# Modulated transformer block with Fourier mixing, gated recurrence and product-key experts

A Trainium2 kernel in raw Bass, and a series of changes to it. Each change is traced through the code, then its result is given.

The kernel loads the token tile xs and computes twelve 512-column chunks of modulation rows by multiplying silu(c) with weights streamed through the two-slot w_mod_ring. The first four chunks are stored to mod_dram and read back as columns for the first modulation; the other eight are computed inside the four-group Fourier loop. Normalised tokens are transposed and modulated into hT, feed the Fourier branch and a gated linear recurrence, and are merged and added back to xs. Expert heads then pick product keys, gather rows into a ring and accumulate them in bank[0] and bank[1]. Each engine runs its own instruction stream, and counted semaphores such as mod_rows, w_mod_loaded and acc_done order the streams.

## The inputs

The reference program's inputs, by name, type and shape:

~~~text
x: float32 [1, 1024, 1024]
c: float32 [1, 1024]
ctx: float32 [1, 256, 1024]
c_ctx: float32 [1024]
w_mod: float32 [1, 1024, 6144]
b_mod: float32 [1, 6144]
norm1_g: float32 [1, 1024]
norm2_g: float32 [1, 1024]
w_in: float32 [1, 1024, 4608]
w_fourier: float32 [1, 512, 1024]
conv_w: float32 [1, 4, 1024]
conv_b: float32 [1, 1024]
lru_wa: float32 [1, 2, 8, 128, 128]
lru_ba: float32 [1, 2, 1024]
lru_wx: float32 [1, 2, 8, 128, 128]
lru_bx: float32 [1, 2, 1024]
lru_lambda: float32 [1, 2, 1024]
w_lru_out: float32 [1, 1024, 1024]
w_out: float32 [1, 1024, 1024]
b_out: float32 [1, 1024]
peer_wq: float32 [1, 1024, 2048]
peer_keys: float32 [1, 8, 2, 128, 128]
peer_u: float32 [1, 16384, 1024]
peer_v: float32 [1, 16384, 1024]
final_g: float32 [1024]
~~~

## The kernel

This version passes the check below. Parts that the changes do not touch are left out, as marked.

~~~python
import concourse.bass as bass
from concourse import mybir
from contextlib import ExitStack
def build_block(nc, t_in, mod_dram, x1_dram, out):
    f32, bf16, u32 = mybir.dt.float32, mybir.dt.bfloat16, mybir.dt.uint32
    ALU, ACT, AXX = mybir.AluOpType, mybir.ActivationFunctionType, mybir.AxisListType.X
    ds = bass.ds
    P = 128
    T, D = out.shape
    TC = t_in["ctx"].shape[0]
    KD = D // P
    NT = T // P
    NTC = TC // P
    G = t_in["wf"].shape[2]
    R = t_in["lru_gates"].shape[0]
    TA = TC + T
    H = 512
    NH = T // H
    MC = t_in["w_mod"].shape[0]
    PH = t_in["keys"].shape[1] // 2
    NK = t_in["keys"].shape[2]
    TOPK = 16
    RING = 8
    BATCH = 4
    NB = TOPK // BATCH
    END_AT = 2
    AHEAD = 2
    NF = NT // 2
    ME = 4
    EPS = 1e-6
    LRU_C = 8.0
    NEG = -3.0e38
    WSLOT = 3584
    ZX0, ZY0, ZGA0, ZGB0 = G, G + R, G + 2 * R, G + 2 * R + KD
    ctx = ExitStack()
    with ctx:
        def sb(name, shape, dt=f32):
            return ctx.enter_context(nc.sbuf_tensor(name, shape, dt))
        def sem(name):
            return ctx.enter_context(nc.semaphore(name))
        xs = sb("xs", [P, NT, D])
        lru = sb("lru", [P, 9 * 1288])
        hT = sb("hT", [P, KD, TA])
        ybT = sb("ybT", [P, KD, T])
        yT = sb("yT", [P, G, T])
        wgt = sb("wgt", [P, 2 * WSLOT])
        consts = sb("consts", [P, P + TOPK + 1])
        ident, iota, ones = consts[:, 0:P], consts[:, P:P + TOPK], consts[:, P + TOPK:P + TOPK + 1]
        head_vecs = sb("head_vecs", [P, 12, R])
        c_cols = sb("c_cols", [P, KD, 2])
        c_silu = sb("c_silu", [P, KD, 2])
        mod_cols = sb("mod_cols", [P, 4, KD])
        gain1 = sb("gain1", [P, 2, KD])
        lam = sb("lam", [P, 8, 2 * R])
        ssq = sb("ssq", [P, NT + NTC])
        rstd = sb("rstd", [P, NT + NTC])
        zero = sb("zero", [P, P])
        small = sb("small", [P, 8])
        s_sb = sb("s_sb", [P, 2, NK])
# ... lines 60 to 68 left out
        top_pos = sb("top_pos", [P, TOPK], u32)
        top_ab = sb("top_ab", [P, 2, TOPK], u32)
        top_abf = sb("top_abf", [P, 2, TOPK])
        picked = sb("picked", [P, 2, TOPK])
        top_exp = sb("top_exp", [P, TOPK])
        soft = sb("soft", [P, 4])
        dots = sb("dots", [P, TOPK])
        gact = sb("gact", [P, BATCH])
        wrow = sb("wrow", [P, BATCH])
        diag = sb("diag", [P, BATCH, P])
        idx_stage = sb("idx_stage", [P, TOPK], u32)
        sq_junk = sb("sq_junk", [P, D], bf16)
        pos_row = lru[:, 0:NT * H].rearrange("p (i n) -> p i n", i=NT)
        pos_col = lru[:, 4096:4608]
        dft_mid = lru[0:1, 5632:5632 + H + 1]
        dft_chan = lru[:, 5632 + T:5632 + T + 4 * P]
        dft_fwd, dft_rev = dft_chan[:, 0:2 * P], dft_chan[:, 2 * P:4 * P]
        mod_stage = lru[:, 8192:9216].rearrange("p (b n) -> p b n", b=2)
        mod_sum = lru[:, 9216:10240].rearrange("p (b n) -> p b n", b=2)
        w_mod_ring = ybT[:, :, :].rearrange("p a n -> p (a n)").rearrange("p (b k n) -> p b k n", b=2, k=KD)
        b_mod = [wgt[0:2, u * WSLOT + 3072:(u + 1) * WSLOT] for u in range(2)]
        xhat = yT[:, 0:2, :]
        ctx_raw = yT[:, 2:2 + NTC, :]
        zfT = yT[:, 0:2, :].rearrange("p a n -> p (a n)")[:, 0:T + 1]
        PQ = lru[:, 0:NF * G * 2 * P].rearrange("p (t g n) -> p t g n", t=NF, g=G)
        pq_mid = lru[0:1, 4096:4096 + G * P]
        def wview(u, at, k):
            return wgt[:, u * WSLOT + at:u * WSLOT + at + k * P].rearrange("p (k n) -> p k n", k=k)
        w_a = [wview(u, 0, KD) for u in range(2)]
        w_b = [wview(u, 1024, KD) for u in range(2)]
        w_g = [wview(u, 2048, 4) for u in range(2)]
        w_l = [wview(u, 2048, KD) for u in range(2)]
        w_f = [wview(u, 3072, G) for u in range(2)]
        dft_t = [wgt[:, u * WSLOT + 1024:u * WSLOT + 1024 + 2 * H + 1] for u in range(2)]
        def larr(i):
            return lru[:, i * 1288:i * 1288 + TA]
        zpad = lru[:, 8 * 1288:8 * 1288 + TA + 6]
        ZL = TC + 3
# ... lines 107 to 109 left out
        sig_a, sig_b = lru[:, 8192:9216], lru[:, 9216:10240]
        hT_flat = hT[:, :, :].rearrange("p a n -> p (a n)")
        ybT_flat = ybT[:, :, :].rearrange("p a n -> p (a n)")
        wq_k = [hT_flat[:, k * 2048:(k + 1) * 2048] for k in range(5)] + \
# ... lines 114 to 119 left out
        gates = lru[:, 10240:11264]
        gain2_row, shift2_row, gate2_row, final_row = (yT[:, j, :] for j in range(4))
        h2T = wgt[:, 0:1024].rearrange("p (k n) -> p k n", k=KD)
        h2_next, h2_cur, x1_front, x1_end, acc_sb, norm2_row = (wgt[:, j * D:(j + 1) * D] for j in range(1, 7))
        bank = [ctx.enter_context(nc.psum_tensor(f"bank{i}", [P, H], f32)) for i in range(8)]
        W_LATE = 7
        w_out_k = [wq_k[k][:, D:2 * D] for k in range(5)] + [gate2_row, final_row, h2_cur]
        merged_tile = [lru[:, 8192:8192 + D].rearrange("p (k n) -> p k n", k=KD),
                       wq_k[5][:, D:2 * D].rearrange("p (k n) -> p k n", k=KD)]
        bout_row, gate1_row, mix_tmp = wq_k[6][:, D:2 * D], x1_end, acc_sb
        setup_loaded = sem("setup_loaded")
        x_loaded = sem("x_loaded")
        silu_done = sem("silu_done")
        w_mod_loaded = [sem("w_mod_loaded0"), sem("w_mod_loaded1")]
        b_mod_loaded = [sem("b_mod_loaded0"), sem("b_mod_loaded1")]
        mod_matmul = sem("mod_matmul")
        mod_rows = sem("mod_rows")
        mod_stored = [sem("mod_stored0"), sem("mod_stored1")]
        mod_cols_loaded = sem("mod_cols_loaded")
        pos_added = sem("pos_added")
        pos_row_added = sem("pos_row_added")
        squares = sem("squares")
        means = sem("means")
        roots = sem("roots")
        lam_dve = sem("lam_dve")
        lam_act = sem("lam_act")
        xhat_ready = sem("xhat_ready")
# ... lines 147 to 218 left out
        out_ready = sem("out_ready")
        out_stored = sem("out_stored")
        SETUP = 5
        block = ctx.enter_context(nc.Block())
        @block.sync
        def _(sp):
            sp.dma_start(consts[:, :], t_in["consts"]).then_inc(setup_loaded, 16)
            sp.dma_start(c_cols[:, :, :], t_in["c_cols"]).then_inc(setup_loaded, 16)
            sp.dma_start(head_vecs[:, :, :], t_in["head_vecs"]).then_inc(setup_loaded, 16)
            sp.dma_start(dft_mid, t_in["dft_mid"]).then_inc(setup_loaded, 16)
            sp.dma_start(dft_chan, t_in["dft_chan"]).then_inc(setup_loaded, 16)
            def load_mod(c):
                sp.dma_start(w_mod_ring[:, c % 2], t_in["w_mod"][c]).then_inc(w_mod_loaded[c % 2], 16)
            def load_mod_bias(c):
                sp.dma_start(b_mod[c % 2], t_in["b_mod"][:, c * H:(c + 1) * H].to_broadcast([2, H]))\
                    .then_inc(b_mod_loaded[c % 2], 16)
            for c in range(2):
                load_mod(c)
                load_mod_bias(c)
            xv = t_in["x"].rearrange("(i p) n -> p i n", p=P)
            for j in range(2):
                sp.dma_start(xs[:, 4 * j:4 * j + 4, :], xv[:, 4 * j:4 * j + 4, :]).then_inc(x_loaded, 16)
            sp.dma_start(pos_row, t_in["pos_row"].rearrange("(i p) n -> p i n", p=P)).then_inc(x_loaded, 16)
            sp.dma_start(pos_col, t_in["pos_col"]).then_inc(x_loaded, 16)
            sp.dma_start(ctx_raw, t_in["ctx"].rearrange("(i p) n -> p i n", p=P)).then_inc(x_loaded, 16)
            for c in range(ME):
                sp.wait_ge(mod_rows, c + 1)
                sp.dma_start(mod_dram[:, c * H:(c + 1) * H], mod_stage[0:2, c % 2, :]).then_inc(mod_stored[c % 2], 16)
                load_mod(c + 2)
                load_mod_bias(c + 2)
            for u in range(2):
                sp.wait_ge(mod_stored[u], 16 * (ME // 2))
            for j in range(2):
                for r in range(2):
                    sp.dma_start(mod_cols[:, 2 * j + r, :],
                                 mod_dram[r:r + 1, j * D:(j + 1) * D].rearrange("a (k p) -> p (a k)", p=P),
                                 allow_slow_non_contiguous=True)\
                        .then_inc(mod_cols_loaded, 16)
            for u in range(2):
                sp.dma_start(w_a[u], t_in["w_in"][u]).then_inc(w_loaded[u], 16)
                sp.dma_start(dft_t[u], t_in["dft_time"][u]).then_inc(dft_loaded[u], 16)
            for g in range(G):
                if 0 < g < G - 1:
                    sp.wait_ge(zf_done, g)
                    sp.dma_start(w_a[(g + 1) % 2], t_in["w_in"][g + 1]).then_inc(w_loaded[(g + 1) % 2], 16)
                for u in range(2):
                    c = ME + 2 * g + u
                    if c + 2 < MC:
                        sp.wait_ge(mod_summed, c - ME + 1)
                        load_mod(c + 2)
                for u in range(2):
                    c = ME + 2 * g + u
                    sp.wait_ge(mod_late, c - ME + 1)
                    sp.dma_start(mod_dram[0:1, c * H:(c + 1) * H], mod_stage[0:1, u, :]).then_inc(mod_stored[u], 16)
                    if c + 2 < MC:
                        load_mod_bias(c + 2)
            for t in range(2, NF):
                sp.wait_ge(dft_used, t - 1)
                sp.dma_start(dft_t[t % 2], t_in["dft_time"][t]).then_inc(dft_loaded[t % 2], 16)
            def load_head(r, u):
                for dst, at in ((w_a[u], ZX0), (w_b[u], ZY0)):
                    sp.dma_start(dst, t_in["w_in"][ds(r + at, 1)].rearrange("a p k n -> (a p) k n")).then_inc(w_loaded[u], 16)
            def load_gates(r, u):
                sp.dma_start(w_g[u], t_in["lru_gates"][ds(r, 1)].rearrange("a p k n -> (a p) k n"))\
                    .then_inc(gate_w_loaded[u], 16)
# ... lines 284 to 296 left out
            def load_merge(d, u):
                for dst, src, at in ((w_a[u], "w_in", ZGA0), (w_f[u], "wf", 0), (w_b[u], "w_in", ZGB0), (w_l[u], "wl", 0)):
                    sp.dma_start(dst, t_in[src][ds(d + at, 1)].rearrange("a p k n -> (a p) k n")).then_inc(w_loaded[u], 16)
# ... lines 300 to 307 left out
            for u in range(2):
                sp.wait_ge(mod_stored[u], 16 * (MC // 2))
            def load_w_out(k):
                sp.dma_start(w_out_k[k], t_in["w_out"][k * P:(k + 1) * P, :]).then_inc(w_out_loaded, 16)
            def load_wq(k, a, b, loaded):
                sp.dma_start(wq_k[k][:, a:b], t_in["wq"][k * P:(k + 1) * P, a:b]).then_inc(loaded, 16)
            def load_row(dst, src, loaded):
                sp.dma_start(dst, src.to_broadcast([P, D])).then_inc(loaded, 16)
            sp.wait_ge(yb_done, KD - 1)
            load_w_out(7)
            sp.wait_ge(ya_done, KD)
            for k in (5, 6):
                load_w_out(k)
            load_row(gain2_row, mod_dram[0:1, 4 * D:5 * D], rows_loaded)
            load_row(shift2_row, mod_dram[0:1, 3 * D:4 * D], rows_loaded)
            sp.wait_ge(gb_done, KD)
            for k in range(5):
                load_w_out(k)
            load_row(gate1_row, mod_dram[0:1, 2 * D:3 * D], gate1_loaded)
            sp.wait_ge(yb_done, KD)
            load_row(bout_row, t_in["b_out"], gate1_loaded)
# ... lines 329 to 333 left out
            def store_x1(i):
                sp.wait_ge(x1_ready, i + 3)
                sp.dma_start(x1_dram[i * P:(i + 1) * P, :], xs[:, i, :]).then_inc(x1_stored, 16)
                sp.wait_ge(x1_stored, 16 * (i + 1))
# ... lines 338 to 347 left out
            def store_out(i):
                sp.wait_ge(out_ready, i + 1)
                sp.dma_start(out[ds(i * P, P), :], acc_sb).then_inc(out_stored, 16)
            def fetch_front(i):
                sp.wait_ge(x1_carried, i)
                sp.dma_start(x1_front, x1_dram[ds(i * P, P), :]).then_inc(x1_front_loaded, 16)
# ... lines 354 to 418 left out
        def _(act):
            act.wait_ge(setup_loaded, 16 * SETUP)
            nc.scalar.activation(c_silu[:, :, :], c_cols[:, :, :], ACT.Silu).then_inc(silu_done, 1)
            act.wait_ge(lam_dve, 1)
            nc.scalar.activation(lam[:, 1, :], lam[:, 0, :], ACT.Exp, scale=-1.0).then_inc(lam_act, 1)
# ... lines 424 to 440 left out
            def modulate(t, u, which, col):
                act.wait_ge(x_transposed, t + 1)
                act.nop(nofuse=True)
                for k in range(4):
                    last = nc.scalar.activation(hT[:, k, col], bank[2 * u][:, k * P:(k + 1) * P], ACT.Identity,
                                                scale=gain1[:, which, k:k + 1], bias=mod_cols[:, which, k:k + 1])
                last.then_inc(h_act, 1)
# ... lines 448 to 466 left out
            def copy_zx(r, first=False):
                act.wait_ge(zx_done, r + 1)
                if not first:
                    act.wait_ge(conv_done, r)
                nc.scalar.activation(zpad[:, 1:1 + TC], bank[2][:, 0:TC], ACT.Copy)
                for j in range(NH):
                    last = nc.scalar.activation(zpad[:, ZL + 1 + j * H:ZL + 1 + (j + 1) * H], bank[j][:, :], ACT.Copy)
                last.then_inc(zx_copied, 1)
            def start_conv(r, first=False):
                if not first:
                    act.wait_ge(gx_done, r)
                act.nop(nofuse=True)
                act.drain()
                w0, cb = head_vecs[:, 0, ds(r, 1)], head_vecs[:, 4, ds(r, 1)]
                nc.scalar.activation(xc[:, 0:TC], zpad[:, 0:TC], ACT.Identity, scale=w0, bias=cb)
                nc.scalar.activation(xc[:, TC:TA], zpad[:, ZL:ZL + T], ACT.Identity, scale=w0, bias=cb)\
                    .then_inc(conv_started, 1)
            def gelu_zy(r):
                act.wait_ge(zy_done, r + 1)
                act.nop(nofuse=True)
                yb_r = ybT[:, ds(r, 1), :].rearrange("p a n -> p (a n)")
                for j in range(NH):
                    last = nc.scalar.activation(yb_r[:, j * H:(j + 1) * H], bank[3 + j][:, :], ACT.Gelu_apprx_tanh)
                last.then_inc(zy_read, 1)
            def lru_head(r, more):
# ... lines 492 to 495 left out
                for m, dst in enumerate((rg[0], ig[0], rg[1], ig[1])):
                    for p, (a, b) in enumerate(pieces):
                        act.wait_ge(gate_done, 12 * r + 3 * m + p + 1)
                        act.nop(nofuse=True)
                        nc.scalar.activation(dst[:, a:b], bank[5 + p][:, 0:b - a], ACT.Sigmoid,
                                             bias=head_vecs[:, 5 + m, ds(r, 1)]).then_inc(gate_read, 1)
                if more:
                    start_conv(r + 1)
# ... lines 504 to 534 left out
            def square_front(i):
                act.wait_ge(x1_front_loaded, 16 * (i + 1))
                nc.scalar.activation(sq_junk[:, :], x1_front, ACT.Square, accum_out=small[:, 0:1]).then_inc(sq2_done, 1)
                act.wait_ge(mean2_done, i + 1)
                nc.scalar.activation(small[:, 1:2], small[:, 1:2], ACT.Sqrt).then_inc(root2_done, 1)
            def copy_h2T(i, b0=2):
                act.wait_ge(h2_transposed, i + 2)
                for j in range(2):
                    last = nc.scalar.activation(h2T[:, 4 * j:4 * j + 4, :].rearrange("p k n -> p (k n)"), bank[b0 + j][:, :],
                                                ACT.Copy)
                last.then_inc(h2T_ready, 1)
            def copy_q(f):
                act.wait_ge(q_done, f + 1)
                nc.scalar.activation(q_sb[:, :], bank[4][:, 0:2 * P], ACT.Copy).then_inc(q_copied, 1)
            def copy_qT(f):
                act.wait_ge(qT_done, f + 1)
                nc.scalar.activation(qT_sb[:, :, :].rearrange("p a n -> p (a n)"), bank[5][:, 0:2 * P], ACT.Copy)\
                    .then_inc(qT_copied, 1)
            def soft_exp(f):
                act.wait_ge(max_ready, f + 1)
                nc.scalar.activation(top_exp[:, :], top_val[:, :], ACT.Exp, bias=soft[:, 0:1],
                                     accum_out=soft[:, 1:2]).then_inc(exp_done, 1)
# ... lines 557 to 567 left out
            def copy_acc(i):
                act.wait_ge(acc_done, i + 1)
                act.wait_ge(out_stored, 16 * (i + 1))
                act.nop(nofuse=True)
                for h in range(2):
                    last = nc.scalar.activation(acc_sb[:, h * H:(h + 1) * H], bank[h][:, :], ACT.Copy)
                last.then_inc(acc_copied, 1)
            def root_end(i):
                act.wait_ge(mean3_done, i + 1)
                nc.scalar.activation(small[:, 4:5], small[:, 4:5], ACT.Sqrt).then_inc(root3_done, 1)
# ... lines 578 to 589 left out
            def tile_body(i, first, last):
                if not first:
                    copy_acc(i - 1)
                with act.Fori(0, END_AT) as h:
                    head(i * PH + h, True)
                if not first:
                    root_end(i - 1)
                with act.Fori(END_AT, PH - AHEAD) as h:
                    head(i * PH + h, True)
                if not last:
                    square_front(i + 1)
                    copy_h2T(i + 1)
                with act.Fori(PH - AHEAD, PH) as h:
                    head(i * PH + h, not last)
            square_front(0)
            copy_h2T(0, 4)
# ... lines 606 to 618 left out
        def _(dve):
            TT, TS, STT = nc.vector.tensor_tensor, nc.vector.tensor_scalar, nc.vector.scalar_tensor_tensor
            dve.wait_ge(setup_loaded, 16 * SETUP)
            nc.vector.memset(zero[:, :], 0.0)
            lam_in = head_vecs[:, 9:11, :].rearrange("p a r -> p (a r)")
            STT(lam[:, 0, :], lam_in, -1.0, lam_in, ALU.mult, ALU.max).then_inc(lam_dve, 1)
# ... lines 625 to 630 left out
            dve.drain()
            TT(lam[:, 4, :], lam[:, 4, :], lam[:, 5, :], ALU.add)
            TT(lam[:, 3, :], lam[:, 3, :], lam[:, 1, :], ALU.mult)
            TT(lam[:, 5, :], lam[:, 5, :], lam[:, 1, :], ALU.mult)
            dve.drain()
            nc.vector.reciprocal(lam[:, 4, :], lam[:, 4, :])
            dve.drain()
            TT(lam[:, 3, :], lam[:, 3, :], lam[:, 4, :], ALU.mult)
            TS(lam[:, 2, :], lam_in, -1.0, 0.0, ALU.mult, ALU.max)
            dve.drain()
            TT(lam[:, 3, :], lam[:, 3, :], lam[:, 5, :], ALU.add)
            dve.drain()
            TT(lam[:, 3, :], lam[:, 3, :], lam[:, 2, :], ALU.add)
            dve.drain()
            TS(lam[:, 6, :], lam[:, 3, :], -LRU_C, None, ALU.mult)
            TS(lam[:, 7, :], lam[:, 3, :], LRU_C, None, ALU.mult).then_inc(lam_dve, 1)
            def mod_row(c):
                dve.wait_ge(mod_matmul, c + 1)
                dve.wait_ge(b_mod_loaded[c % 2], 16 * (c // 2 + 1))
                if c >= 2:
                    dve.wait_ge(mod_stored[c % 2], 16)
                TT(mod_stage[0:2, c % 2, :], bank[c % 2][0:2, :], b_mod[c % 2], ALU.add).then_inc(mod_rows, 1)
            mod_row(0)
            mod_row(1)
            dve.wait_ge(x_loaded, 16 * 5)
            with dve.Fori(0, NT) as i:
                xt = xs[:, ds(i, 1), :].rearrange("p a n -> p (a n)")
                pr = pos_row[:, ds(i, 1), :].rearrange("p a n -> p (a n)")
                TT(xt[:, 0:H], xt[:, 0:H], pr, ALU.add).then_inc(pos_row_added, 1)
            mod_row(2)
            mod_row(3)
            dve.wait_ge(squares, 1)
            TS(ssq[:, :], ssq[:, :], 1.0 / D, EPS, ALU.mult, ALU.add).then_inc(means, 1)
            dve.wait_ge(roots, 1)
            nc.vector.reciprocal(rstd[:, :], rstd[:, :])
            dve.drain()
            def normalise(u, xin, col):
                TS(xhat[:, u, :], xin, rstd[:, col], None, ALU.mult).then_inc(xhat_ready, 1)
            def normalise_latent(i, u):
                normalise(u, xs[:, ds(i, 1), :].rearrange("p a n -> p (a n)"), ds(i, 1))
            def modulate(t, u, which, col):
                dve.wait_ge(x_transposed, t + 1)
                for k in range(4, KD):
                    last = TS(hT[:, k, col], bank[2 * u + 1][:, (k - 4) * P:(k - 3) * P], gain1[:, which, k:k + 1],
                              mod_cols[:, which, k:k + 1], ALU.mult, ALU.add)
                last.then_inc(h_dve, 1)
# ... lines 677 to 685 left out
                normalise_latent(i, i)
            with dve.Fori(0, NT // 2 - 1) as n:
                for u in range(2):
                    i = 2 * n + u
                    modulate(NTC + i, u, 0, ds(TC + i * P, P))
                    normalise_latent(i + 2, u)
            for u in range(2):
                i = NT - 2 + u
                modulate(NTC + i, u, 0, slice(TC + i * P, TC + (i + 1) * P))
            nc.vector.memset(zfT[:, H:H + 1], 0.0)
            with dve.Fori(0, G) as g:
                for u in range(2):
                    dve.wait_ge(w_mod_loaded[u], 16 * (g + ME // 2 + 1))
                    TS(mod_sum[:, u, :], w_mod_ring[:, u, 0, :], c_silu[:, 0, 0:1], None, ALU.mult)
                    for k in range(1, KD):
                        dve.drain()
                        last = STT(mod_sum[:, u, :], w_mod_ring[:, u, k, :], c_silu[:, k, 0:1], mod_sum[:, u, :],
                                   ALU.mult, ALU.add)
                    last.then_inc(mod_summed, 1)
                dve.wait_ge(zf_done, g + 1)
                nc.vector.tensor_copy(zfT[:, T:T + 1], bank[1][:, 0:1])
                nc.vector.tensor_copy(zfT[:, T - 1:H:-1], bank[1][:, 1:H]).then_inc(zf_copied, 1)
                dve.wait_ge(pq_done, g + 1)
                nc.vector.tensor_copy(pq_mid[:, ds(g * P, P)], bank[6][0:1, 2 * P:3 * P])
                for t in range(NF // 2, NF):
                    last = nc.vector.tensor_copy(PQ[:, t, ds(g, 1), :].rearrange("p a n -> p (a n)"), bank[4 + t][:, 0:2 * P])
                last.then_inc(pq_copied, 1)
                for u in range(2):
                    dve.wait_ge(mod_stored[u], 16 * (g + ME // 2))
                    dve.wait_ge(b_mod_loaded[u], 16 * (g + ME // 2 + 1))
                    TT(mod_stage[0:1, u, :], bank[2 + u][0:1, :], b_mod[u][0:1, :], ALU.add).then_inc(mod_late, 1)
            for g in range(G):
                dve.wait_ge(y_even_copied, g + 1)
                odd = bank[2 * g + 1]
                TT(yT[:, g, T - 1:H:-1], yT[:, g, 1:H], odd[:, 1:H], ALU.subtract)
                TT(yT[:, g, 1:H], yT[:, g, 1:H], odd[:, 1:H], ALU.add)
                nc.vector.tensor_copy(yT[:, g, H:H + 1], odd[:, 0:1]).then_inc(y_copied, 1)
            for a, b in ((0, 1), (1 + TC, ZL + 1), (ZL + 1 + T, ZL + T + 3)):
                last = nc.vector.memset(zpad[:, a:b], 0.0)
            last.then_inc(lam_dve, 1)
            def convolve(r):
                dve.wait_ge(conv_started, r + 1)
# ... lines 728 to 735 left out
            def lru_head(r, more):
                for v in range(2):
                    dve.wait_ge(gate_read, 3 + 12 * r + 6 * (v + 1))
                    last = TT(ig[v], ig[v], xc, ALU.mult)
                last.then_inc(gx_done, 1)
                if more:
# ... lines 742 to 748 left out
                dve.wait_ge(norm_root, 2 * r + 1)
                TT(rg[0], rg[0], ig[0], ALU.mult)
                dve.wait_ge(norm_root, 2 * r + 2)
                TT(rg[1], rg[1], ig[1], ALU.mult)
                dve.drain()
                nc.vector.tensor_tensor_scan(out=ig[0], data0=ag[0], data1=rg[0], initial=0.0, op0=ALU.mult, op1=ALU.add)
# ... lines 755 to 760 left out
                dve.drain()
                TT(tmp[:, 0:T], ig[0][:, TC:TA], ig[1][:, TC:TA], ALU.add)
                dve.drain()
                yb_r = ybT[:, ds(r, 1), :].rearrange("p a n -> p (a n)")
                TT(yb_r, yb_r, tmp[:, 0:T], ALU.mult).then_inc(yb_ready, 1)
                dve.drain()
            convolve(0)
# ... lines 768 to 770 left out
            with dve.Fori(0, KD) as d:
                for sig, prod, read, dst, b0 in ((ga_read, ya_done, ya_read, sig_a, 2), (gb_read, yb_done, yb_read, sig_b, 6)):
                    dve.wait_ge(sig, d + 2)
                    dve.wait_ge(prod, d + 1)
                    for j in range(NH):
                        last = TT(dst[:, j * H:(j + 1) * H], dst[:, j * H:(j + 1) * H], bank[b0 + j][:, :], ALU.mult)
                    last.then_inc(read, 1)
                dve.drain()
                TT(merged[:, ds(d, 1), :].rearrange("p a n -> p (a n)"), sig_a, sig_b, ALU.add).then_inc(merge_done, 1)
            dve.wait_ge(gate1_loaded, 16 * 2)
            TT(bout_row, bout_row, gate1_row, ALU.mult).then_inc(bout_gated, 1)
            dve.wait_ge(rows_loaded, 16 * 3)
            STT(gain2_row, gain2_row, 1.0, norm2_row, ALU.add, ALU.mult)
            def residual(i):
                u = i % 2
                dve.wait_ge(mix_done, i + 3)
                for j in range(2):
                    TT(mix_tmp[:, j * H:(j + 1) * H], bank[2 * u + j][:, :], gate1_row[:, j * H:(j + 1) * H], ALU.mult)
                dve.drain()
                dve.wait_ge(bias_added, i + 1)
                TT(xs[:, i, :], xs[:, i, :], mix_tmp, ALU.add).then_inc(x1_ready, 1)
                dve.drain()
            def front_norm(i):
# ... lines 794 to 800 left out
                dve.drain()
                TT(h2_next, h2_next, shift2_row, ALU.add).then_inc(h2_ready, 1)
            def top16(vals, rep, val_out, idx_out):
                nc.vector.max(val_out[:, 0:8], vals)
                dve.drain()
                nc.vector.max_index(idx_out[:, 0:8], val_out[:, 0:8], vals)
                nc.vector.match_replace(out=rep, in_to_replace=val_out[:, 0:8], in_values=vals, imm_value=NEG)
                dve.drain()
                nc.vector.max(val_out[:, 8:16], rep)
                dve.drain()
                nc.vector.max_index(idx_out[:, 8:16], val_out[:, 8:16], rep)
            def pick_keys(f):
                dve.wait_ge(score_done, f + 1)
                nc.vector.tensor_copy(s_sb[:, :, :].rearrange("p a n -> p (a n)"), bank[6][:, 0:2 * NK])\
                    .then_inc(score_copied, 1)
                dve.drain()
                for p in range(2):
                    top16(s_sb[:, p, :], s_rep[:, :], key_val[:, p, :], key_idx[:, p, :])
                dve.drain()
# ... lines 820 to 848 left out
            def dot_batch(j, b):
                for k in range(b * BATCH, (b + 1) * BATCH):
                    dve.wait_ge(landed[k % RING], 16 * (TOPK // RING * j + k // RING + 1))
                    last = STT(dot_junk[:, k % 2, :], ring[k % RING][:, 0:D], 1.0, h2_cur, ALU.mult, ALU.mult,
                               accum_out=dots[:, k:k + 1])
                    if k % BATCH == BATCH - 1:
                        last.then_inc(dots_done, 1)
                    if k % 2:
                        dve.drain()
            def finish(i):
                dve.wait_ge(acc_copied, i + 2)
                TT(acc_sb, acc_sb, gate2_row, ALU.mult)
                dve.drain()
                TT(acc_sb, acc_sb, x1_end, ALU.add)
                dve.drain()
                STT(dot_junk[:, 0, :], acc_sb, 1.0, acc_sb, ALU.mult, ALU.mult, accum_out=small[:, 3:4])
# ... lines 865 to 870 left out
            def head(j, front):
                for b in range(NB - 1):
                    dot_batch(j, b)
                if front:
                    pick_keys(j + AHEAD)
                dot_batch(j, NB - 1)
                if front:
                    pick_experts(j + AHEAD)
            def tile_body(i, first, last):
                nc.vector.tensor_copy(h2_cur, h2_next)
                dve.drain()
                with dve.Fori(0, END_AT) as h:
                    head(i * PH + h, True)
                if not first:
                    finish(i - 1)
                nc.vector.tensor_copy(x1_end, x1_front).then_inc(x1_carried, 1)
                dve.drain()
                with dve.Fori(END_AT, PH - AHEAD) as h:
                    head(i * PH + h, True)
                if not last:
                    front_norm(i + 1)
                with dve.Fori(PH - AHEAD, PH) as h:
                    head(i * PH + h, not last)
            residual(0)
            residual(1)
# ... lines 896 to 903 left out
            tile_body(0, True, False)
            dve.wait_ge(late_rows_loaded, 16 * 2)
            with dve.Fori(1, NT - 1) as i:
                tile_body(i, False, False)
            tile_body(NT - 1, False, True)
            finish(NT - 1)
        @block.tensor
        def _(pe):
            mm = nc.tensor.matmul
            pe.wait_ge(silu_done, 1)
            for c in range(ME):
                u = c % 2
                pe.wait_ge(w_mod_loaded[u], 16 * (c // 2 + 1))
                if c >= 2:
                    pe.wait_ge(mod_rows, c - 1)
                for k in range(KD):
                    last = mm(bank[u][0:2, :], c_silu[:, k, :], w_mod_ring[:, u, k, :], start=(k == 0), stop=(k == KD - 1))
                last.then_inc(mod_matmul, 1)
            pe.wait_ge(mod_rows, ME)
            def transpose_tile(t, u):
                pe.wait_ge(xhat_ready, t + 1)
                for k in range(KD):
                    last = nc.tensor.transpose(bank[2 * u + k // 4][:, (k % 4) * P:(k % 4 + 1) * P],
                                               xhat[:, u, k * P:(k + 1) * P], ident)
                last.then_inc(x_transposed, 1)
            for u in range(2):
                transpose_tile(u, u)
            with pe.Fori(1, (NT + NTC) // 2) as n:
                for u in range(2):
# ... lines 933 to 937 left out
            pe.wait_ge(h_dve, NT + NTC)
            def project(dst, w, cols, k_n=KD, src=hT):
                for k in range(k_n):
                    last = mm(dst, w[:, k, :], src[:, k, cols], start=(k == 0), stop=(k == k_n - 1))
                return last
            with pe.Fori(0, G // 2) as n:
                for u in range(2):
# ... lines 945 to 950 left out
                    for v in range(2):
                        mm(bank[2 + v][0:1, :], ones, mod_sum[:, v, :], start=True, stop=True)
                    pe.wait_ge(zf_copied, 2 * g + 2)
                    mm(bank[6][0:1, 2 * P:3 * P], zfT[:, T:T + 1], dft_fwd[:, 0:P], start=True, stop=True)
                    for t in range(NF):
                        mm(bank[4 + t][:, 0:2 * P], zfT[:, t * P:(t + 1) * P], dft_fwd, start=True, stop=False)
                        last = mm(bank[4 + t][:, 0:2 * P], zfT[:, H + t * P:H + (t + 1) * P], dft_rev,
                                  start=False, stop=True)
                    last.then_inc(pq_done, 1)
                    pe.wait_ge(pq_copied, 2 * g + 2)
            pe.wait_ge(mod_late, MC - ME)
            for t in range(NF):
                pe.wait_ge(dft_loaded[t % 2], 16 * (t // 2 + 1))
                dft = dft_t[t % 2]
                for g in range(G):
                    even, odd = bank[2 * g], bank[2 * g + 1]
                    p_t, q_t = PQ[:, t, g, 0:P], PQ[:, t, g, P:2 * P]
                    mid = pq_mid[:, g * P:(g + 1) * P]
                    mm(even[:, :], p_t, dft[:, 0:H], start=(t == 0), stop=False)
                    if t == NF - 1:
                        mm(even[:, :], mid, dft_mid[:, 0:H], start=False, stop=True)
                        mm(odd[:, 0:1], mid, dft_mid[:, H:H + 1], start=False, stop=False)
                    if t > 0:
                        mm(odd[:, 0:1], p_t, dft[:, H:H + 1], start=False, stop=False)
                    last = mm(odd[:, :], q_t, dft[:, H + 1:2 * H + 1], start=(t == 0), stop=(t == NF - 1))
                    if t == 0:
                        last = mm(odd[:, 0:1], p_t, dft[:, H:H + 1], start=False, stop=False)
                    if t == NF - 1:
                        last.then_inc(y_done, 1)
# ... lines 980 to 982 left out
            def project_zx(r, u, loads):
                pe.wait_ge(w_loaded[u], 16 * (G // 2) + 32 * loads)
                pe.wait_ge(zx_copied, r + 1)
                project(bank[2][:, 0:TC], w_a[u], slice(0, TC))
                for j in range(NH):
                    last = project(bank[j][:, :], w_a[u], slice(TC + j * H, TC + (j + 1) * H))
                last.then_inc(zx_done, 1)
            def project_zy(r, u):
                pe.wait_ge(zy_read, r + 1)
                for j in range(NH):
                    last = project(bank[3 + j][:, :], w_b[u], slice(TC + j * H, TC + (j + 1) * H))
                last.then_inc(zy_done, 1)
            def lru_gates(r, u, loads):
                pe.wait_ge(gate_w_loaded[u], 16 * loads)
                pe.wait_ge(conv_done, r + 1)
                for m in range(4):
                    for p, (a, b) in enumerate([(0, TC), (TC, TC + H), (TC + H, TA)]):
                        pe.wait_ge(gate_read, 12 * r + 3 * m + p + 1)
                        mm(bank[5 + p][:, 0:b - a], w_g[u][:, m, :], xc[:, a:b], start=True, stop=True)\
                            .then_inc(gate_done, 1)
# ... lines 1003 to 1014 left out
            def project_ga(d, u, n):
                pe.wait_ge(w_loaded[u], 16 * (G // 2) + 32 * (R // 2) + 64 * (n + 1))
                pe.wait_ge(ga_read, d + 1)
                for j in range(NH):
                    last = project(bank[j][:, :], w_a[u], slice(TC + j * H, TC + (j + 1) * H))
                last.then_inc(ga_done, 1)
            def merge_chunk(d, u, n_next=None):
# ... lines 1022 to 1028 left out
                last.then_inc(gb_done, 1)
                if n_next is not None:
                    project_ga(d + 1, 1 - u, n_next)
                pe.wait_ge(yb_read, d + 1)
# ... lines 1033 to 1050 left out
            def mix_half(i, u, j):
                if j == 0:
                    pe.wait_ge(tile_staged, i + 1)
                    pe.wait_ge(x1_ready, i + 1)
                for k in range(KD):
                    last = mm(bank[2 * u + j][:, :], merged_tile[u][:, k, :], w_out_k[k][:, j * H:(j + 1) * H],
                              start=(k == 0), stop=(k == KD - 1))
                if j == 1:
                    last.then_inc(mix_done, 1)
# ... lines 1060 to 1063 left out
            def transpose_h2(i, b0=2):
                pe.wait_ge(h2_ready, i + 1)
                pe.wait_ge(h2T_ready, i + 1)
                for k in range(KD):
                    last = nc.tensor.transpose(bank[b0 + k // 4][:, (k % 4) * P:(k % 4 + 1) * P],
                                               h2_next[:, k * P:(k + 1) * P], ident)
                last.then_inc(h2_transposed, 1)
            def query(f, h):
                pe.wait_ge(q_copied, f + 1)
                for k in range(KD):
                    last = mm(bank[4][:, 0:2 * P], h2T[:, k, :], wq_k[k][:, ds(h * 2 * P, 2 * P)],
                              start=(k == 0), stop=(k == KD - 1))
                last.then_inc(q_done, 1)
            def query_T(f):
                pe.wait_ge(q_copied, f + 2)
                pe.wait_ge(qT_copied, f + 1)
                for p in range(2):
                    last = nc.tensor.transpose(bank[5][:, p * P:(p + 1) * P], q_sb[:, p * P:(p + 1) * P], ident)
                last.then_inc(qT_done, 1)
            def scores(f, h):
                pe.wait_ge(qT_copied, f + 2)
                pe.wait_ge(score_copied, f + 1)
                for p in range(2):
                    last = mm(bank[6][:, p * NK:(p + 1) * NK], qT_sb[:, p, :],
                              keys_T[:, ds(2 * h + p, 1), :].rearrange("p a n -> p (a n)"), start=True, stop=True)
                last.then_inc(score_done, 1)
            def acc_edge(start):
                for c in range(2):
                    last = mm(bank[c][:, :], zero[:, :], shift2_row[:, c * H:(c + 1) * H], start=start, stop=not start,
                              skip_group_check=True)
                return last
            def add_rows(j, b):
                for k in range(b * BATCH, (b + 1) * BATCH):
                    pe.wait_ge(diag_done, TOPK * j + k + 1)
                    for c in range(2):
                        last = mm(bank[c][:, :], diag[:, k % BATCH, :], ring[k % RING][:, D + c * H:D + (c + 1) * H],
                                  start=False, stop=False, skip_group_check=True)
                    last.then_inc(ring_free, 1)
            def head(j, front, h):
                f = j + AHEAD
                if front:
                    query(f, h)
# ... lines 1106 to 1113 left out
            def tile_body(i, last, first=False):
# ... lines 1115 to 1121 left out
                with pe.Fori(PH // 2 - AHEAD if first else 0, PH - AHEAD) as h:
                    head(i * PH + h, True, h + AHEAD)
                if not last:
                    transpose_h2(i + 1)
                    pe.wait_ge(h2T_ready, i + 3)
                    pe.nop(nofuse=True)
                with pe.Fori(0, AHEAD) as h:
                    head(i * PH + PH - AHEAD + h, not last, h)
                acc_edge(False).then_inc(acc_done, 1)
            pe.wait_ge(gb_read, KD + 1)
# ... lines 1132 to 1154 left out
def kernel(**inputs):
# ... lines 1156 to 1159 left out
    P, GRID_W, TOPK = 128, 64, 16
    x = inputs["x"][0]
    T, D = x.shape
    KD = D // P
    cc = np.ascontiguousarray
    def cols(a):
        a = np.asarray(a)
        return np.moveaxis(a.reshape(a.shape[:-1] + (a.shape[-1] // P, P)), -1, 0)
    def chunks(w, width):
        k, n = w.shape
        return cc(w.reshape(k // P, P, n // width, width).transpose(2, 1, 0, 3))
    nf = D // 4
    omega = 1.0 / (10000.0 ** (np.arange(nf, dtype=np.float64) / nf))
    er = np.repeat(np.arange(T // GRID_W), GRID_W)[:, None] * omega[None]
    ec = np.tile(np.arange(GRID_W), P // GRID_W)[:, None] * omega[None]
# ... lines 1175 to 1179 left out
    iota = np.tile(np.arange(TOPK), (P, 1))
# ... lines 1181 to 1183 left out
    A = {
# ... lines 1185 to 1205 left out
    A = {k: cc(v) for k, v in A.items()}
    nc = bacc.Bacc("TRN2", target_bir_lowering=False, num_devices=1)
    t_in = {k: nc.dram_tensor("in_" + k, v.shape, my.dt.from_np(v.dtype), kind="ExternalInput").ap() for k, v in A.items()}
    out = nc.dram_tensor("out_tokens", (T, D), my.dt.float32, kind="ExternalOutput").ap()
    mod_dram = nc.dram_tensor("modulation_rows", (2, 6 * D), my.dt.float32, kind="Internal").ap()
    x1_dram = nc.dram_tensor("x1_tokens", (T, D), my.dt.float32, kind="Internal").ap()
# ... lines 1212 to 1215 left out
~~~

## The check

Each version is built for the chip and then run in the instruction-level simulator with its race detector on. The run must end, and the outputs must be finite and agree with the reference within bounds. A version can fail by a data race (a PSUM bank conflict among them), a semaphore race, a deadlock, NaN or inf, wrong values, a read of memory that it has not written, or a refusal by the build. The simulator fills memory that was never written with NaN and refuses most reads of bytes that still belong to an earlier tile.

## Change 1, to the kernel above

~~~diff
--- before.py
+++ after.py
@@ -78,6 +78,7 @@
         diag = sb("diag", [P, BATCH, P])
         idx_stage = sb("idx_stage", [P, TOPK], u32)
         sq_junk = sb("sq_junk", [P, D], bf16)
+        zero_bf = zero[:, :].bitcast(bf16)
         pos_row = lru[:, 0:NT * H].rearrange("p (i n) -> p i n", i=NT)
         pos_col = lru[:, 4096:4608]
         dft_mid = lru[0:1, 5632:5632 + H + 1]
@@ -1088,9 +1089,9 @@
                               keys_T[:, ds(2 * h + p, 1), :].rearrange("p a n -> p (a n)"), start=True, stop=True)
                 last.then_inc(score_done, 1)
             def acc_edge(start):
-                for c in range(2):
-                    last = mm(bank[c][:, :], zero[:, :], shift2_row[:, c * H:(c + 1) * H], start=start, stop=not start,
-                              skip_group_check=True)
+                for c in range(4):
+                    last = mm(bank[c // 2][:, (c % 2) * 2 * P:(c % 2 + 1) * 2 * P], zero_bf[:, 0:P], zero_bf,
+                              start=start, stop=not start, skip_group_check=True)
                 return last
             def add_rows(j, b):
                 for k in range(b * BATCH, (b + 1) * BATCH):
~~~

The opening and closing matmuls that acc_edge issues on bank[0] and bank[1] become four half-bank bf16 matmuls, with both operands taken from zero through the new view zero_bf. Two things are to be checked: whether both halves of each bank hold a zero sum for add_rows after two start=True matmuls in that bank, and whether zero_bf supplies 2 * P zero columns for each half.

Each `bank` is `[P, H]` in f32, so 512 columns fill one 2 KiB PSUM bank. Indices c = 0 and 1 write columns 0:256 and 256:512 of bank[0], and c = 2 and 3 do the same in bank[1]. The Trainium skill's page "PSUM — Partial Sum Buffer" states that a group's first matmul clears the written bits of its whole bank but not the data. After the second one, columns 0:256 hold zeros with clear bits and columns 256:512 hold zeros with set bits. `add_rows` then writes all 512 columns with `start=False`: it overwrites zeros in one half and adds to zeros in the other, giving the same sum and setting every bit. The four closing matmuls add zero.

`zero` is `[P, P]` in f32, or 512 bytes per partition, which is 256 bf16 elements. The memset of 0.0 covers all of them, and both halves of an f32 zero are bf16 zeros. `zero_bf[:, 0:P]` gives 128 output partitions, and `zero_bf` streams 256 columns into each 256-column half.

Verdict: it passes the check.

Result: the version passed the check.

## Change 2, on top of change 1

~~~diff
--- before.py
+++ after.py
@@ -245,8 +245,9 @@
             for c in range(ME):
                 sp.wait_ge(mod_rows, c + 1)
                 sp.dma_start(mod_dram[:, c * H:(c + 1) * H], mod_stage[0:2, c % 2, :]).then_inc(mod_stored[c % 2], 16)
-                load_mod(c + 2)
                 load_mod_bias(c + 2)
+                if c >= 2:
+                    load_mod(c + 2)
             for u in range(2):
                 sp.wait_ge(mod_stored[u], 16 * (ME // 2))
             for j in range(2):
~~~

In the sync engine's ME loop, load_mod_bias(c + 2) now comes first, and load_mod(c + 2) is issued only when c is at least 2. Two things are to be checked: whether w_mod_loaded reaches every count awaited by the tensor engine without needing a later mod_rows, and whether w_mod_ring holds chunk c whenever the matmuls or the mod_sum loop read it as chunk c.

Before the ME loop, `load_mod(c)` runs for chunks 0 and 1, which brings each `w_mod_loaded` to 16. Inside the loop, the call `load_mod(c + 2)` now runs only for c = 2 and 3, so the next weights issued are chunks 4 and 5. At its own c = 2 the tensor engine executes `pe.wait_ge(w_mod_loaded[u], 16 * (c // 2 + 1))`, which asks w_mod_loaded[0] for 32. The next load on that semaphore is that of chunk 4, which stands behind `sp.wait_ge(mod_rows, c + 1)` with c = 2, a wait for 3.

`mod_row(0)` and `mod_row(1)` bring mod_rows to 2. The third increment belongs to `mod_row(2)`, which first waits for mod_matmul at 3. That count comes from the tensor engine's third group, the one held at 32. The sync engine waits for the vector engine, that for the tensor engine, and that for the sync engine.

The ring has a second fault: chunks 2 and 3 are never loaded, so slot 0 still holds chunk 0. The blocked wait precedes any such read, so the deadlock is met first.

Verdict: it deadlocks.

Result: the version deadlocked.

~~~text
DeadlockException: Deadlock detected!
simulate(): machine quiescent with 6 timeline(s) still parked — deadlock:
  Core 0: SP waits for DVE, DVE waits for PE, PE waits for SP.
  The program has branches, so an instruction said to be still to come may never run.
  Core 0: SP is stuck at I-73 (DMACopy, kernel.py:247): mod_rows (Sem108) is 2 and must be >= 3. DVE I-3236 (TensorTensor, kernel.py:654) would add 1, but comes 1 instruction after I-3235, where DVE is stuck; 1 more instruction would add to it.
  Core 0: DVE is stuck at I-3235 (EventSemaphore, just before kernel.py:654): mod_matmul (Sem107) is 2 and must be >= 3. PE I-5030 (Matmult, kernel.py:922) would add 1, but comes 8 instructions after I-5022, where PE is stuck; 1 more instruction would add to it.
[cut]
~~~

## Change 3, on top of change 1

This one passes the check and is taken as given; later changes start from it.

~~~diff
--- before.py
+++ after.py
@@ -87,6 +87,9 @@
         mod_stage = lru[:, 8192:9216].rearrange("p (b n) -> p b n", b=2)
         mod_sum = lru[:, 9216:10240].rearrange("p (b n) -> p b n", b=2)
         w_mod_ring = ybT[:, :, :].rearrange("p a n -> p (a n)").rearrange("p (b k n) -> p b k n", b=2, k=KD)
+        w_mod_first = hT[:, :, :].rearrange("p a n -> p (a n)")[:, 0:2 * KD * H].rearrange("p (b k n) -> p b k n", b=2, k=KD)
+        def w_mod_place(c):
+            return w_mod_first[:, c - 2] if c in (2, 3) else w_mod_ring[:, c % 2]
         b_mod = [wgt[0:2, u * WSLOT + 3072:(u + 1) * WSLOT] for u in range(2)]
         xhat = yT[:, 0:2, :]
         ctx_raw = yT[:, 2:2 + NTC, :]
~~~

## Change 4, on top of change 3

~~~diff
--- before.py
+++ after.py
@@ -91,6 +91,7 @@
         def w_mod_place(c):
             return w_mod_first[:, c - 2] if c in (2, 3) else w_mod_ring[:, c % 2]
         b_mod = [wgt[0:2, u * WSLOT + 3072:(u + 1) * WSLOT] for u in range(2)]
+        b_mod_first = wgt[0:2, 1024:1024 + 2 * H]
         xhat = yT[:, 0:2, :]
         ctx_raw = yT[:, 2:2 + NTC, :]
         zfT = yT[:, 0:2, :].rearrange("p a n -> p (a n)")[:, 0:T + 1]
@@ -135,6 +136,8 @@
         x_loaded = sem("x_loaded")
         silu_done = sem("silu_done")
         w_mod_loaded = [sem("w_mod_loaded0"), sem("w_mod_loaded1")]
+        w_mod_first_loaded = [sem("w_mod_first_loaded0"), sem("w_mod_first_loaded1")]
+        b_mod_first_loaded = sem("b_mod_first_loaded")
         b_mod_loaded = [sem("b_mod_loaded0"), sem("b_mod_loaded1")]
         mod_matmul = sem("mod_matmul")
         mod_rows = sem("mod_rows")
@@ -232,24 +235,26 @@
             sp.dma_start(dft_mid, t_in["dft_mid"]).then_inc(setup_loaded, 16)
             sp.dma_start(dft_chan, t_in["dft_chan"]).then_inc(setup_loaded, 16)
             def load_mod(c):
-                sp.dma_start(w_mod_ring[:, c % 2], t_in["w_mod"][c]).then_inc(w_mod_loaded[c % 2], 16)
+                loaded = w_mod_first_loaded[c % 2] if c in (2, 3) else w_mod_loaded[c % 2]
+                sp.dma_start(w_mod_place(c), t_in["w_mod"][c]).then_inc(loaded, 16)
             def load_mod_bias(c):
                 sp.dma_start(b_mod[c % 2], t_in["b_mod"][:, c * H:(c + 1) * H].to_broadcast([2, H]))\
                     .then_inc(b_mod_loaded[c % 2], 16)
             for c in range(2):
                 load_mod(c)
                 load_mod_bias(c)
+            sp.dma_start(b_mod_first, t_in["b_mod"][:, 2 * H:4 * H].to_broadcast([2, 2 * H])).then_inc(b_mod_first_loaded, 16)
+            for c in range(2, ME):
+                load_mod(c)
             xv = t_in["x"].rearrange("(i p) n -> p i n", p=P)
             for j in range(2):
                 sp.dma_start(xs[:, 4 * j:4 * j + 4, :], xv[:, 4 * j:4 * j + 4, :]).then_inc(x_loaded, 16)
+            for c in range(ME):
+                sp.wait_ge(mod_rows, c + 1)
+                sp.dma_start(mod_dram[:, c * H:(c + 1) * H], mod_stage[0:2, c % 2, :]).then_inc(mod_stored[c % 2], 16)
             sp.dma_start(pos_row, t_in["pos_row"].rearrange("(i p) n -> p i n", p=P)).then_inc(x_loaded, 16)
             sp.dma_start(pos_col, t_in["pos_col"]).then_inc(x_loaded, 16)
             sp.dma_start(ctx_raw, t_in["ctx"].rearrange("(i p) n -> p i n", p=P)).then_inc(x_loaded, 16)
-            for c in range(ME):
-                sp.wait_ge(mod_rows, c + 1)
-                sp.dma_start(mod_dram[:, c * H:(c + 1) * H], mod_stage[0:2, c % 2, :]).then_inc(mod_stored[c % 2], 16)
-                load_mod(c + 2)
-                load_mod_bias(c + 2)
             for u in range(2):
                 sp.wait_ge(mod_stored[u], 16 * (ME // 2))
             for j in range(2):
@@ -258,6 +263,9 @@
                                  mod_dram[r:r + 1, j * D:(j + 1) * D].rearrange("a (k p) -> p (a k)", p=P),
                                  allow_slow_non_contiguous=True)\
                         .then_inc(mod_cols_loaded, 16)
+            for c in range(ME, ME + 2):
+                load_mod(c)
+                load_mod_bias(c)
             for u in range(2):
                 sp.dma_start(w_a[u], t_in["w_in"][u]).then_inc(w_loaded[u], 16)
                 sp.dma_start(dft_t[u], t_in["dft_time"][u]).then_inc(dft_loaded[u], 16)
@@ -650,19 +658,21 @@
             TS(lam[:, 7, :], lam[:, 3, :], LRU_C, None, ALU.mult).then_inc(lam_dve, 1)
             def mod_row(c):
                 dve.wait_ge(mod_matmul, c + 1)
-                dve.wait_ge(b_mod_loaded[c % 2], 16 * (c // 2 + 1))
-                if c >= 2:
+                if c < 2:
+                    dve.wait_ge(b_mod_loaded[c], 16)
+                    bias = b_mod[c]
+                else:
+                    dve.wait_ge(b_mod_first_loaded, 16)
                     dve.wait_ge(mod_stored[c % 2], 16)
-                TT(mod_stage[0:2, c % 2, :], bank[c % 2][0:2, :], b_mod[c % 2], ALU.add).then_inc(mod_rows, 1)
-            mod_row(0)
-            mod_row(1)
+                    bias = b_mod_first[:, (c - 2) * H:(c - 1) * H]
+                TT(mod_stage[0:2, c % 2, :], bank[c % 2][0:2, :], bias, ALU.add).then_inc(mod_rows, 1)
+            for c in range(ME):
+                mod_row(c)
             dve.wait_ge(x_loaded, 16 * 5)
             with dve.Fori(0, NT) as i:
                 xt = xs[:, ds(i, 1), :].rearrange("p a n -> p (a n)")
                 pr = pos_row[:, ds(i, 1), :].rearrange("p a n -> p (a n)")
                 TT(xt[:, 0:H], xt[:, 0:H], pr, ALU.add).then_inc(pos_row_added, 1)
-            mod_row(2)
-            mod_row(3)
             dve.wait_ge(squares, 1)
             TS(ssq[:, :], ssq[:, :], 1.0 / D, EPS, ALU.mult, ALU.add).then_inc(means, 1)
             dve.wait_ge(roots, 1)
@@ -699,7 +709,7 @@
             nc.vector.memset(zfT[:, H:H + 1], 0.0)
             with dve.Fori(0, G) as g:
                 for u in range(2):
-                    dve.wait_ge(w_mod_loaded[u], 16 * (g + ME // 2 + 1))
+                    dve.wait_ge(w_mod_loaded[u], 16 * (g + 2))
                     TS(mod_sum[:, u, :], w_mod_ring[:, u, 0, :], c_silu[:, 0, 0:1], None, ALU.mult)
                     for k in range(1, KD):
                         dve.drain()
@@ -716,7 +726,7 @@
                 last.then_inc(pq_copied, 1)
                 for u in range(2):
                     dve.wait_ge(mod_stored[u], 16 * (g + ME // 2))
-                    dve.wait_ge(b_mod_loaded[u], 16 * (g + ME // 2 + 1))
+                    dve.wait_ge(b_mod_loaded[u], 16 * (g + 2))
                     TT(mod_stage[0:1, u, :], bank[2 + u][0:1, :], b_mod[u][0:1, :], ALU.add).then_inc(mod_late, 1)
             for g in range(G):
                 dve.wait_ge(y_even_copied, g + 1)
@@ -917,11 +927,11 @@
             pe.wait_ge(silu_done, 1)
             for c in range(ME):
                 u = c % 2
-                pe.wait_ge(w_mod_loaded[u], 16 * (c // 2 + 1))
+                pe.wait_ge(w_mod_first_loaded[u] if c >= 2 else w_mod_loaded[u], 16)
                 if c >= 2:
                     pe.wait_ge(mod_rows, c - 1)
                 for k in range(KD):
-                    last = mm(bank[u][0:2, :], c_silu[:, k, :], w_mod_ring[:, u, k, :], start=(k == 0), stop=(k == KD - 1))
+                    last = mm(bank[u][0:2, :], c_silu[:, k, :], w_mod_place(c)[:, k, :], start=(k == 0), stop=(k == KD - 1))
                 last.then_inc(mod_matmul, 1)
             pe.wait_ge(mod_rows, ME)
             def transpose_tile(t, u):
~~~

Chunks 2 and 3 of the modulation weights and biases are loaded early into w_mod_first and b_mod_first under new semaphores, and all four mod_row calls precede the position add. Two things are to be checked: whether every read of w_mod_first and b_mod_first ends before hT and dft_t overwrite them, and whether w_mod_loaded and b_mod_loaded at 16 * (g + 2) mean chunk ME + 2 * g + u has landed.

The tensor engine reads `w_mod_first` only for c = 2 and 3, each after `w_mod_first_loaded[u]` reaches 16. The next writers of hT, the two `modulate` functions, wait on x_transposed; the `load_w_out` writes through hT_flat come later still, after gb_done. Transposes follow `pe.wait_ge(mod_rows, ME)`, and the fourth mod_rows comes from `mod_row(3)`, which waited for mod_matmul at 4. The weight reads are therefore complete before hT is written. `b_mod_first` is columns 1024:2048 of wgt, inside dft_t[0] at 1024:2049. The sync engine loads dft_t only after waiting for mod_rows at 4, by which time `mod_row(2)` and `mod_row(3)` have read their biases.

On w_mod_loaded[u] the increments are chunk u, then 4 + u, 6 + u, 8 + u and 10 + u. Chunk ME + 2 * g + u is number g + 2, so at g = 3 the wait is 80 against five loads of 16. Chunks 4 and 5 are issued after mod_rows at 4, and each later load after mod_summed for the chunk before it in its slot, so the counts of two loads never mix. The biases on b_mod_loaded[u] follow the same series, with mod_late in place of mod_summed.

The vector engine runs all four `mod_row` calls before `dve.wait_ge(x_loaded, 16 * 5)`, so the sync engine's mod_rows waits, now ahead of the pos_row, pos_col and ctx_raw loads, are met.

Verdict: it passes the check.

Result: the version passed the check.
